# A change to a kernel

A Trainium2 kernel in raw Bass. Each change is traced through the code before it is run; then its result is given, and at the end why.

## The inputs

From the reference program:

~~~python
D_MODEL = 1024
BATCH = 1
SEQ = 256
DEPTH = 2
DEC_BATCH = 1
DEC_SEQ = 32
PAST_LEN = 512
CHUNK = 64
HEAD_DIM = 64
A_HEADS = 4
IDX_HEADS = 8
IDX_DIM = 32
TOPK_MAX = 256
B_GROUPS = 4
B_CHUNK = 128
C_HEADS = 4
D_HEADS = 4
BRANCH_WIDTH = 4 * HEAD_DIM
N_BRANCH = 4
D_FF = 2816
CONV_W = 3
Q_BLOCK = 128
ROPE_THETA = 10000.0
EPS = 1e-6
F_BIAS_INIT = 2.0
IN_SIZES = (A_HEADS * HEAD_DIM, A_HEADS * HEAD_DIM, A_HEADS * HEAD_DIM,
            IDX_HEADS * IDX_DIM, IDX_DIM, IDX_HEADS,
            B_GROUPS * HEAD_DIM, B_GROUPS * HEAD_DIM,
            C_HEADS * HEAD_DIM, C_HEADS * HEAD_DIM, C_HEADS * HEAD_DIM, C_HEADS,
            D_HEADS * HEAD_DIM, D_HEADS * HEAD_DIM, D_HEADS * HEAD_DIM)
IN_COLS = sum(IN_SIZES)
kernel_name = 'hybrid_streaming_encoder_step'
~~~

The reference program's inputs, by name, type and shape:

~~~text
x_prompt: float32 [1, 256, 1024]
x_sample: float32 [1, 32, 1024]
cache_a_k: float32 [2, 1, 512, 4, 64]
cache_a_v: float32 [2, 1, 512, 4, 64]
cache_a_kidx: float32 [2, 1, 512, 32]
cache_c_k: float32 [2, 1, 512, 4, 64]
cache_c_v: float32 [2, 1, 512, 4, 64]
cache_c_logf: float32 [2, 1, 512, 4]
cache_d_k: float32 [2, 1, 512, 4, 64]
cache_d_v: float32 [2, 1, 512, 4, 64]
state_ffn_conv: float32 [2, 1, 2, 5632]
c_prompt: float32 [1, 1024]
c_sample: float32 [1, 1024]
norm1_g: float32 [2, 1024]
norm2_g: float32 [2, 1024]
w_mod: float32 [2, 1024, 6144]
b_mod: float32 [2, 6144]
w_in: float32 [2, 1024, 3116]
f_bias: float32 [2, 4]
lnv_g: float32 [2, 256]
lnv_b: float32 [2, 256]
w_spatial: float32 [2, 4, 128, 128]
b_spatial: float32 [2, 4, 128]
w_branch: float32 [2, 4, 256, 1024]
w_gate: float32 [2, 1024, 4096]
b_gate: float32 [2, 4096]
w_out: float32 [2, 1024, 1024]
w_up: float32 [2, 1024, 5632]
w_conv: float32 [2, 3, 5632]
b_conv: float32 [2, 5632]
w_down: float32 [2, 2816, 1024]
final_g: float32 [1024]
~~~

## The kernel

This version passes the check below. Parts that the changes do not touch are left out, as marked.

~~~python
from contextlib import ExitStack
import concourse.bass as bass
from concourse import mybir
F32 = mybir.dt.float32
F32R = mybir.dt.float32r
ALU = mybir.AluOpType
ACT = mybir.ActivationFunctionType
X = mybir.AxisListType.X
P = 128
DM = 1024
DEPTH = 2
TP, TS = 256, 32
T = TP + TS
# ... lines 14 to 19 left out
KT = DM // P
FT = FF // P
# ... lines 22 to 36 left out
PIECE = 1024
NMOD = 48
MOD_A = 16
MOD_A_PAIRS, MOD_PAIRS = MOD_A // 2, NMOD // 2
MOD_B_PAIRS = MOD_PAIRS - MOD_A_PAIRS
MOD_BLOCKS = NMOD // 4
Q_IN, Q_GATE, Q_BRANCH, Q_OUT, Q_UP = 0, 26, 58, 66, 74
# ... lines 44 to 46 left out
IN_CHUNKS = ((0, 1), (1, 3), (3, 5), (5, 7), (7, 8), (8, 8))
# ... lines 48 to 96 left out
NSPLIT = Q_DOWN + KT * 3
NPIECE = NMOD + NSPLIT
RING = 4
AHEAD = 3
NI, NU = 6, 4
C_ID, C_ONE = 0, P
C_EPS = 2 * P
C_QS = C_EPS + 8
# ... lines 105 to 112 left out
NCONST = C_HALF + 2
# ... lines 114 to 116 left out
V_CB = V_CONV + 3 * 2 * FT
# ... lines 118 to 123 left out
CC = T + 2
GAP = 2 + TP
UPB, SILB, PRODB = 0, 4, 6
def encoder(nc, x_fm, mod_first, mod_vecs, c_fm, stream, vecs, consts, final_g, keys_t, vals, kidx_t, logf_past, w_sp_t,
            y_fm, o_proj, o_ki, o_vb, o_logf, o_conv):
    with ExitStack() as ctx:
# ... lines 130 to 142 left out
        raw, _, _ = place("raw", [P, RING, PIECE], F32)
        whi, _, _ = place("whi", [P, RING, PIECE], F32R)
        wlo, _, _ = place("wlo", [P, RING, PIECE], F32R)
        cst, _, _ = place("cst", [P, NCONST], F32)
        vec, _, _ = place("vec", [P, NVEC], F32)
        x, _, _ = place("x", [P, KT, T], F32)
        work, work_at, _ = place("work", [P, KT, T], F32)
        hh, _, _ = place("hh", [P, KT, CC], F32R)
        hl, _, _ = place("hl", [P, KT, CC], F32R)
        oh, _, _ = place("oh", [P, KT, CC], F32R)
        ol, _, _ = place("ol", [P, KT, CC], F32R)
# ... lines 154 to 161 left out
        first, _, n = place("first", [P, MOD_A, PIECE], F32, at=proj_at)
# ... lines 163 to 200 left out
        mod, _, _ = place("mod", [P, NMOD, 2], F32)
        mvec, _, _ = place("mvec", [P, DEPTH * NMV], F32)
        norm_a, _, _ = place("norm_a", [P, 2, KT, 2], F32)
# ... lines 204 to 206 left out
        rstd, _, _ = place("rstd", [P, T], F32)
        shifts, _, _ = place("shifts", [P, NI, 2], F32)
        ctx.enter_context(nc.sbuf_tensor("fence", [P, top[0] - base + 64], mybir.dt.uint8))
        ps = ctx.enter_context(nc.psum_tensor("ps", [P, 8, 512], F32))
        flat = ps[:].rearrange("p b n -> p (b n)")
        def sem(name):
            return ctx.enter_context(nc.semaphore(name))
        per_layer = {}
        def signal(name, n):
            per_layer[name] = n
            return sem(name)
        raw_loaded = [sem(f"raw_loaded{s}") for s in range(RING)]
        bank_free = [sem(f"bank_free{b}") for b in range(2)]
        TILES2 = (DOWN_TILE + KT) // 2
        start_loaded = sem("start_loaded")
        consts_loaded = sem("consts_loaded")
        y_stored = sem("y_stored")
        vecs_loaded = signal("vecs_loaded", 3 * 16)
        kix_loaded = signal("kix_loaded", 16)
        kv_d_loaded = signal("kv_d_loaded", 2 * 16)
        kv_c_loaded = signal("kv_c_loaded", 2 * 16)
        kv_a_loaded = signal("kv_a_loaded", 2 * 16)
# ... lines 229 to 234 stand in the diff
        hi_ready = signal("hi_ready", NSPLIT)
        lo_ready = signal("lo_ready", NSPLIT)
        piece_done = signal("piece_done", NSPLIT + 24)
        rows_taken = signal("rows_taken", 2)
        rows_turned = signal("rows_turned", 2)
        mod_ready = signal("mod_ready", 2)
        squared = signal("squared", 2 * KT)
        squares_added = signal("squares_added", 2 * KT)
        sums_ready = signal("sums_ready", 2)
        rstd_guess = signal("rstd_guess", 2)
        x_scaled = signal("x_scaled", 2 * KT)
        h_scaled = signal("h_scaled", 2 * KT)
        hh_ready = signal("hh_ready", 2 * KT)
        hl_ready = signal("hl_ready", 2 * KT)
        uh_ready = signal("uh_ready", 2 * KT)
        ul_ready = signal("ul_ready", 2 * KT)
        in_scaled = signal("in_scaled", NI)
# ... lines 252 to 315 left out
        fah_ready = signal("fah_ready", FT)
        fal_ready = signal("fal_ready", FT)
        c_ready, c_exp, c_sig = sem("c_ready"), sem("c_exp"), sem("c_sig")
        y_ready = sem("y_ready")
        fin = [sem(f"final{i}") for i in range(6)]
# ... lines 321 to 327 stand in the diff
            return l * n + ((n if k is None else k) + start_at.get(signal.name, 0))
        def taken(l, tiles):
            return l * TILES2 + (tiles + 1)
        def slot_for(l, piece):
            return (l * NSPLIT + piece) % RING
        def loaded(l, piece, more=0):
            at = l * NSPLIT + piece
            return more + 16 * sum(len(parts_of(n % NSPLIT)) for n in range(at % RING, at + 1, RING))
        def mod_pairs(l):
            return MOD_PAIRS if l + 1 < DEPTH else MOD_B_PAIRS
        act_own, dve_own = sem("act_own"), sem("dve_own")
# ... lines 339 to 344 left out
        def split_at(n):
            return [q for q in range(AHEAD, Q_OUT + AHEAD) if max(done(q - RING), 0) == n]
# ... lines 347 to 354 left out
        @block.sync
        def _(sp):
            rounds = stream.rearrange("l (r s) p n -> l r s p n", s=2)
            sp.dma_start(cmod[:, :, 0:2], c_fm).then_inc(c_loaded, 16)
# ... lines 359 to 369 stand in the diff
                        sp.dma_start(raw[:, slot + j, :], rounds[l, pair, j]).then_inc(raw_loaded[slot + j], 16)
                def load_piece(q):
                    slot = slot_for(l, q)
                    if l or q >= RING:
                        sp.wait_ge(lo_ready, upto(l, lo_ready, q - RING + 1))
                    for tile, a, e, c in parts_of(q):
                        o = raw[:, slot, c * P:(c + e - a) * P]
                        if tile[0] == "branch":
                            w = stream[l, NMOD + NIN + 4 * KT + 2 * BRANCHES[tile[1]] + tile[2] // 4]
                            n = tile[2] % 4 * P
                            sp.dma_start(o.rearrange("p (k n) -> p k n", n=P),
                                         w.rearrange("p (k n) -> p k n", k=2)[:, a:e, n:n + P]).then_inc(raw_loaded[slot], 16)
# ... lines 382 to 388 stand in the diff
                    sp.dma_start(fg[:], final_g).then_inc(consts_loaded, 16)
                sp.wait_ge(bank_free[0], taken(l, 0))
                sp.wait_ge(bank_free[1], taken(l, 0))
                sp.wait_ge(mod_ready, upto(l, mod_ready, 0))
# ... lines 393 to 395 left out
                def split_rounds(a, b, at):
                    with sp.Fori(0, (b - a) // 2) as r:
                        for i in range(2):
                            sp.wait_ge(lo_ready, upto(l, lo_ready, r * 4 + 2 * (a + i) - 2))
                            load(r * 2 + at // 2 + a + i, slot_for(l, 2 * (a + i)))
                def load_mod(n):
                    sp.wait_ge(mod_read, upto(l, mod_read, n))
# ... lines 403 to 406 left out
                for q in range(RING, Q_OUT):
# ... lines 408 to 426 left out
                    if q == first_store:
                        sp.wait_ge(roped, upto(l, roped))
                        sp.wait_ge(f_ready, upto(l, f_ready))
                        sp.sem_inc(settled, 1)
# ... lines 431 to 441 left out
            for k in range(0, KT, 2):
                sp.wait_ge(y_ready, k // 2 + 1)
                sp.dma_start(y_fm[:, k:k + 2, :], work[:, k:k + 2, :]).then_inc(y_stored, 16)
# ... lines 445 to 448 left out
        def _(pool):
            for s in (*bank_free, lo_ready, piece_done, tail_stored):
                pool.sem_inc(s, 1)
            for l in range(DEPTH):
                def low(slot, q):
                    pool.wait_ge(hi_ready, upto(l, hi_ready, q + 1))
                    nc.gpsimd.tensor_tensor(wlo[:, slot, :], raw[:, slot, :], whi[:, slot, :].bitcast(F32),
                                                  ALU.subtract).then_inc(lo_ready, 1)
                def lows(a, b):
                    n = (b - a) // RING
                    if n:
                        with pool.Fori(0, n) as r:
                            for j in range(RING):
                                low(slot_for(l, a + j), r * RING + (a + j))
                    for q in range(a + n * RING, b):
                        low(slot_for(l, q), q)
                def norm_low(n, a=0, b=KT):
                    high, dst, src, w = (hh, hl, work, T) if n == 1 else (oh, ol, hup, CC)
                    for k in range(a, b):
                        pool.wait_ge(hh_ready, upto(l, hh_ready, (n - 1) * KT + k + 1))
                        nc.gpsimd.tensor_tensor(dst[:, k, 0:w], src[:, k, :], high[:, k, 0:w].bitcast(F32),
                                                ALU.subtract).then_inc(hl_ready, 1)
                def lows_and_norm(q, n, steps):
                    for pieces, a, b in steps:
                        lows(q, q + pieces)
                        q += pieces
                        norm_low(n, a, b)
# ... lines 476 to 485 stand in the diff
        @block.tensor
        def _(pe):
            mm = nc.tensor.matmul
            ident = cst[:, C_ID:C_ID + P]
# ... lines 490 to 492 left out
            def mod_quad(bank, j, half, pieces):
                for g in range(4):
                    at = 32 * (4 * half + g)
                    i = mm(ps[32 * g:32 * g + 32, bank, :], cpad[:, at + 30 - 2 * j:at + 62 - 2 * j],
                           pieces[g // 2][:, (g % 2) * 512:(g % 2 + 1) * 512], start=(j + half == 0), stop=True,
                           skip_group_check=True)
                i.then_inc(mod_read, 1)
            def mod_turn(bank, blocks, taken_rows):
                pe.wait_ge(rows_taken, taken_rows)
                for m in range(4):
                    i = mm(ps[:, bank, m * 32:m * 32 + 2 * blocks], mod_rows[:, m * P:(m + 1) * P],
                           sel[:, 0:2 * blocks], start=True, stop=True, skip_group_check=True)
                i.then_inc(rows_turned, 1)
            def sum_squares(l, n):
# ... lines 507 to 519 stand in the diff
                    m = n - MOD_B_PAIRS
                    if m == 0:
                        pe.wait_ge(mod_ready, upto(l, mod_ready, 1))
                    k = n if m < 0 else m
                    mod_quad(MOD_BANK, k // 2, k % 2, [mraw[:, i, :] for i in range(2)])
                def product(out, slot, wcols, terms, ready=None, before=0):
                    n = len(terms)
                    for i, (k, high, low) in enumerate(terms):
                        if ready is not None:
                            pe.wait_ge(ready, upto(l, ready, before + i + 1))
                        a, b = k * P * wcols[0] + wcols[1] * P, k * P * wcols[0] + wcols[1] * P + P
                        mm(out, whi[:, slot, a:b], high, start=(i == 0 and wcols[2]), stop=False)
                        mm(out, whi[:, slot, a:b], low, start=False, stop=False)
                        last = mm(out, wlo[:, slot, a:b], high, start=False, stop=(i == n - 1 and wcols[3]))
                    return last
                h_terms = [(k, hh[:, k, 0:T], hl[:, k, 0:T]) for k in range(KT)]
# ... lines 536 to 543 left out
                def mixer_tile(n, out, terms, ready=None):
                    for i, (high, low) in enumerate(terms):
                        q, c = divmod(CHUNK0[n] + i, KT)
                        if i == 0 or c == 0:
                            pe.wait_ge(lo_ready, upto(l, lo_ready, q + 1))
# ... lines 549 to 554 left out
                    last.then_inc(piece_done, 1)
                pe.wait_ge(mod_ready, upto(l, mod_ready, 0))
                pe.sem_inc(settled, 1)
                def swap(n):
# ... lines 559 to 561 left out
                    pe.wait_ge(bank_free[t % 2], taken(l, t // 2 + 1))
# ... lines 563 to 569 left out
                    mm(ps[:, SWAP_BANK[n], 0:T], cst[:, perm:perm + P], proj[:, t, :], start=True, stop=True).then_inc(swapped, 1)
# ... lines 571 to 684 left out
                def sample_logits(n, k_t):
# ... lines 686 to 690 left out
                    else:
                        pe.wait_ge(kv_a_loaded, upto(l, kv_a_loaded))
                        pe.sem_inc(settled, 1)
# ... lines 694 to 746 left out
                def attend(n, k, q_t, k_t, v_t):
                    if k == 0:
                        pe.wait_ge(probs_tok, upto(l, probs_tok, 4 * n))
                        pe.wait_ge(roped, upto(l, roped))
                        pe.sem_inc(settled, 1)
# ... lines 752 to 773 left out
                def branch_tile(q):
# ... lines 775 to 778 left out
                    if j < 0:
                        pe.wait_ge(bank_free[TURN0[q] % 2], taken(l, TURN0[q] // 2))
# ... lines 781 to 786 left out
                    mixer_tile(q, ps[:, branch_bank(q), 0:T],
                               [(oh[:, 2 * i + k, 0:T], ol[:, 2 * i + k, 0:T]) for k in range(2)])
                for q, tile in enumerate(TILES):
                    if tile[0] == "branch":
                        if late(tile) >= 0:
                            branch_tile(q)
                        continue
                    t = slot_of(tile)
                    if l == 0 and t == 1:
                        continue
                    if l == 0 and t == 0:
                        pe.wait_ge(lo_ready, upto(l, lo_ready, 2))
                        for b in range(2):
                            pe.wait_ge(bank_free[b], taken(l, 0))
                        for k, high, low in h_terms:
                            pe.wait_ge(hl_ready, upto(l, hl_ready, k + 1))
                            for b in range(2):
                                i = product(ps[:, b, 0:T], b, (1, 0, k == 0, k == KT - 1), [(k, high, low)])
# ... lines 805 to 815 stand in the diff
                        i.then_inc(piece_done, 1)
# ... lines 817 to 823 stand in the diff
                        swap(n)
                    if t == 6:
                        pe.wait_ge(bank_free[MISC % 2], taken(l, MISC // 2 + 1))
                        for b, (a, n) in enumerate(((0, P), (P, P), (TP, TS))):
                            i = mm(ps[0:n, 7, 8 * b:8 * b + IH], proj[WROW:WROW + IH, MISC, a:a + n],
# ... lines 829 to 833 left out
                    if t == 8:
                        pe.wait_ge(w_read, upto(l, w_read))
                        mm(ps[:, 7, 32:32 + IH], cst[0:TS, C_REP:C_REP + P], small[0:TS, 32:40], start=True, stop=True).then_inc(w_spread, 1)
# ... lines 837 to 850 left out
                    if t == 19:
                        pe.wait_ge(scored, upto(l, scored))
                        pe.wait_ge(bank_free[0], taken(l, NIN // 2 - 5))
                        pe.wait_ge(bank_free[1], taken(l, NIN // 2 - 5))
                        pe.sem_inc(settled, 1)
# ... lines 856 to 897 left out
                for m in range(KT):
                    t = OUT_TILE + m
                    pe.wait_ge(lo_ready, upto(l, lo_ready, Q_OUT + m + 1))
                    pe.wait_ge(bank_free[t % 2], taken(l, t // 2))
                    product(ps[:, t % 2, 0:T], slot_for(l, Q_OUT + m), (1, 0, True, True), merged_terms,
                            merged_l if m == 0 else None).then_inc(piece_done, 1)
                def up_piece(slot, q, bank, convolved_tiles, ready=None):
                    pe.wait_ge(lo_ready, upto(l, lo_ready, q + 1))
                    if convolved_tiles is not None:
                        pe.wait_ge(convolved, upto(l, convolved, convolved_tiles))
                    product(ps[:, bank, 2:2 + CC], slot, (1, 0, True, True), up_terms, ready, KT).then_inc(piece_done, 1)
                for j in range(NU):
                    pe.wait_ge(lo_ready, upto(l, lo_ready, Q_UP + j + 1))
# ... lines 911 to 916 left out
                    i.then_inc(piece_done, 1)
                pe.wait_ge(pads_ready, upto(l, pads_ready, 2))
                def up_highs_first(slot, q, bank, convolved_tiles, ready=None):
                    o = ps[:, bank, 2:2 + CC]
                    pe.wait_ge(hi_ready, upto(l, hi_ready, q + 1))
# ... lines 922 to 928 left out
                    pe.wait_ge(lo_ready, upto(l, lo_ready, q + 1))
                    for k, high, low in up_terms:
                        i = mm(o, wlo[:, slot, k * P:(k + 1) * P], high, start=False, stop=(k == KT - 1))
                    i.then_inc(piece_done, 1)
# ... lines 933 to 938 left out
                pe.sem_inc(settled, 1)
                for m in range(KT):
                    k0 = 0
                    t = DOWN_TILE + m
                    pe.wait_ge(bank_free[t % 2], taken(l, t // 2))
                    for c in range(3):
                        n = 3 * m + c
                        pe.wait_ge(lo_ready, upto(l, lo_ready, Q_DOWN + n + 1))
# ... lines 947 to 949 left out
                        product(ps[:, t % 2, 0:CC], slot_for(l, Q_DOWN + n), (1, 0, c == 0, c == 2), terms).then_inc(piece_done, 1)
                        k0 += DOWN_SPLIT[c]
            pe.wait_ge(squares_added, upto(DEPTH, squares_added, -1))
            mm(ps[:, 7, 0:T], cst[:, C_ONE:C_ONE + P], work[:, 0, :], start=True, stop=False)
            pe.wait_ge(squared, upto(DEPTH, squared, 0))
            mm(ps[:, 7, 0:T], cst[:, C_ONE:C_ONE + P], work[:, KT - 1, :], start=False, stop=True).then_inc(sums_ready, 1)
        @block.scalar
        def _(act):
            A = nc.scalar.activation
            eps = cst[:, C_EPS:C_EPS + 1]
            def exp_and_log():
                nc.scalar.preload_act_table_set("natural_log_exp_and_others")
            exp_and_log()
            act.wait_ge(c_loaded, 16)
            A(cmod[:, :, 2:4], cmod[:, :, 0:2], ACT.Exp, scale=-1.0).then_inc(c_exp, 1)
            act.wait_ge(x_loaded, 16)
# ... lines 966 to 972 stand in the diff
                    ins.then_inc(act_own, 1)
                    act.wait_ge(act_own, count[0] + at)
                def high(q):
                    slot = slot_for(l, q)
                    act.wait_ge(raw_loaded[slot], loaded(l, q))
                    if l or q >= RING:
                        act.wait_ge(piece_done, upto(l, piece_done, done(q - RING)))
                    else:
                        act.wait_ge(piece_done, upto(l, piece_done, 0))
                    A(whi[:, slot, :], raw[:, slot, :], ACT.Copy).then_inc(hi_ready, 1)
                def high_in_loop(r, q, k, step):
                    slot = slot_for(l, q)
                    act.wait_ge(raw_loaded[slot], loaded(l, q, r * (16 * step // RING)))
                    act.wait_ge(piece_done, upto(l, piece_done, r * step + k))
                    A(whi[:, slot, :], raw[:, slot, :], ACT.Copy).then_inc(hi_ready, 1)
# ... lines 988 to 994 left out
                def square(m, tile):
                    act.wait_ge(bank_free[tile % 2], taken(l, tile // 2 + 1))
                    A(work[:, m, :] if m else ps[:, 7, 0:T], x[:, m, :], ACT.Square).then_inc(squared, 1)
                def u_high(n, m):
                    u = oh if n == 1 else hh
                    for g, (a, b, o) in enumerate(((0, TP, 0), (TP, T, TP + 2))):
                        i = A(u[:, m, o:o + b - a], x[:, m, a:b], ACT.Copy, scale=norm_a[:, n - 1, m, g:g + 1])
                    i.then_inc(uh_ready, 1)
                def root(n):
                    act.wait_ge(sums_ready, upto(l, sums_ready, n))
                    in_order(A(rstd[:], ps[:, 7, 0:T], ACT.Ln, scale=1.0 / DM, bias=eps))
                    A(rstd[:], rstd[:], ACT.Exp, scale=-0.5).then_inc(rstd_guess, 1)
                def norm_high(n, a, b):
                    h, src, w = (hh, work, T) if n == 1 else (oh, hup, CC)
                    for k in range(a, b):
# ... lines 1010 to 1034 stand in the diff
                def take_gate(q, b, m):
                    g, t = KT * b + m, TURN0[q]
                    act.wait_ge(piece_done, upto(l, piece_done, q + 1))
                    if g - GB >= KT:
                        act.wait_ge(weighted, upto(l, weighted, g - GB - KT + 1))
                    elif g >= GB:
                        n = TURN0[branch_no(g - GB)]
                        act.wait_ge(bank_free[n % 2], taken(l, n // 2 + 1))
                    v = V_GATE + KT * BRANCHES[b] + m
                    A(gb[:, g % GB, :], ps[:, t % 2, 0:T], ACT.Sigmoid if g in DIRECT else ACT.Identity,
                      bias=vec[:, v:v + 1]).then_inc(bank_free[t % 2], 1)
                def sigmoid(a, b):
                    for g in (b - 2, b - 1):
                        n = TURN0[gate_no(g)]
                        act.wait_ge(bank_free[n % 2], taken(l, n // 2 + 1))
# ... lines 1050 to 1053 left out
                def rows_out(sample_bank, taken_out):
                    A(vt[:, 0:2, :], ps[:, 4, :].rearrange("p (c n) -> p c n", c=2), ACT.Copy)
                    A(vt[0:TS, 2, :], ps[0:TS, sample_bank, 0:256], ACT.Copy).then_inc(taken_out, 1)
                def soft_log(out, in_, logged):
                    in_order(A(out, in_, ACT.Abs))
                    in_order(A(out, out, ACT.Exp, scale=-1.0))
                    A(out, out, ACT.Ln, bias=1.0).then_inc(logged, 1)
# ... lines 1061 to 1070 left out
                def z_weights(h):
# ... lines 1072 to 1074 left out
                    A(d_wt[:, h % 2, :], ps[:, 2 + h % 2, :], ACT.Exp).then_inc(wt_ready, 1)
                def take_out(j, t):
                    A(oh[:, t, 0:T], ps[:, 6 + j, 0:T], ACT.Copy).then_inc(oh_ready, 1)
# ... lines 1078 to 1123 left out
                    if k == 10:
                        act.wait_ge(pv_done, upto(l, pv_done, 4 * n + 4))
                        for j in range(2):
                            take_out(j, 4 * (1 - n) + j)
                def merged_high(m):
# ... lines 1129 to 1135 stand in the diff
                        if tile[1] == NB - 1 and tile[2] + 1 in LAST_GROUPS.values():
                            group = {e: a for a, e in LAST_GROUPS.items()}[tile[2] + 1]
                            for m in range(group, tile[2] + 1):
                                merged_high(m)
                        continue
# ... lines 1141 to 1146 left out
                    if t == 8:
                        act.wait_ge(bank_free[0], taken(l, (BV + 2) // 2))
                        act.wait_ge(bank_free[1], taken(l, (BV + 2) // 2))
# ... lines 1150 to 1154 left out
                    if t == 13:
                        act.wait_ge(var_ready, upto(l, var_ready))
                        in_order(A(rstd[:], ps[:, 7, 0:T], ACT.Ln, scale=1.0 / 256, bias=eps))
                        A(rstd[:], rstd[:], ACT.Exp, scale=-0.5).then_inc(b_guess, 1)
                    if t == 14:
# ... lines 1160 to 1163 left out
                        A(fx, fx, ACT.Ln, bias=1.0).then_inc(f_log, 1)
# ... lines 1165 to 1181 left out
                    if t == 24:
                        act.wait_ge(znew_logw, upto(l, znew_logw))
                        A(d_new[:, 1, :].rearrange("p (b n) -> p b n", b=2), znew, ACT.Exp).then_inc(wnew_ready, 1)
# ... lines 1185 to 1198 left out
                        attend(0, t - 32, CQ)
                    if 42 < t <= 52:
                        attend(1, t - 42, AQ)
                    if t in BULK:
                        sigmoid(*BULK[t])
# ... lines 1204 to 1210 stand in the diff
                high(Q_OUT + AHEAD)
                act.wait_ge(merged_l, upto(l, merged_l))
                u_shift(2)
                for m in range(KT):
                    square(m, OUT_TILE + m)
                    u_high(2, m)
                    high(Q_OUT + m + 1 + AHEAD)
                    if m == 3:
                        exp_and_log()
                root(2)
                nc.scalar.preload_act_table_set("silu_and_others")
                def shift_up(j):
                    act.wait_ge(up_scaled, upto(l, up_scaled, j + 1))
                    for g, (a, n) in enumerate(((2, TP), (4 + TP, TS))):
# ... lines 1225 to 1232 left out
                def up_tile(p, odd, g, r):
# ... lines 1234 to 1241 left out
                    bank = up_bank(u) if r is None and p == 0 else UPB + u
                    A(conv[:, u, :], ps[:, bank, 2:2 + CC], ACT.Identity, scale=vec[:, at(V_CONV + 2 * 2 * FT + g * FT)],
                      bias=vec[:, at(V_CB + g * FT)])
                    ends = ps[:, bank:bank + 1, TP:TP + 68].rearrange("p o (s c) -> p o s c", s=2)[:, :, :, 0:2]
                    A(tail[:, at(g * FT)], ends, ACT.Copy).then_inc(tap_ready, 1)
# ... lines 1247 to 1254 left out
                def product_high(p, odd):
                    act.wait_ge(product_ready, upto(l, product_ready, p + 1))
                    A(fah[:, bass.ds(p, 1), :] if not isinstance(p, int) else fah[:, p:p + 1, :],
                            ps[:, PRODB + odd:PRODB + odd + 1, 0:CC], ACT.Copy).then_inc(fah_ready, 1)
# ... lines 1259 to 1294 left out
            act.wait_ge(sums_ready, upto(DEPTH, sums_ready, 1))
            A(rstd[:], ps[:, 7, 0:T], ACT.Ln, scale=1.0 / DM, bias=eps).then_inc(fin[2], 1)
            act.wait_ge(fin[2], 1)
            A(rstd[:], rstd[:], ACT.Exp, scale=-0.5).then_inc(fin[3], 1)
        @block.vector
        def _(dve):
# ... lines 1301 to 1308 left out
            V.tensor_tensor(cpad[:].rearrange("p (k n) -> p k n", n=32)[:, 0:KT, 30:32], cs, cmod[:, :, 0:2], ALU.mult).then_inc(c_sig, 1)
# ... lines 1310 to 1314 left out
            def add_square(l, n, k):
                at = (n - 2) * KT + k + 1
                dve.wait_ge(squared, upto(l, squared, at))
                if k == 0:
                    dve.sem_inc(squares_added, 1)
# ... lines 1320 to 1324 left out
            def mod_take(bank, pairs_read):
                dve.wait_ge(mod_read, pairs_read)
                V.tensor_copy(mod_rows[:], ps[:, bank, :]).then_inc(rows_taken, 1)
            def mod_add(bank, turned_rows, m0, blocks, at):
                dve.wait_ge(rows_turned, turned_rows)
                for m in range(4):
                    tiles = slice(m0 + m, m0 + 4 * blocks, 4)
                    i = V.tensor_tensor(mod[:, tiles, :],
                                        ps[:, bank, m * 32:m * 32 + 2 * blocks].rearrange("p (j g) -> p j g", g=2),
                                        mvec[:, at + m:at + 4 * blocks:4].unsqueeze(2).broadcast_to([P, blocks, 2]), ALU.add)
                i.then_inc(mod_ready, 1)
            def norm_scale(link, n, scale_at, g_at):
                link(V.tensor_scalar(norm_a[:, n], mod[:, scale_at:scale_at + KT, :], 1.0, None, ALU.add))
                link(V.tensor_tensor(norm_a[:, n], norm_a[:, n], mvec[:, g_at].unsqueeze(2).broadcast_to([P, KT, 2]), ALU.mult))
            dve.wait_ge(start_loaded, 16 * 2)
            quarter = lambda g: cst[:, C_ID + 32 * g:C_ID + 32 * g + 32]
# ... lines 1341 to 1344 left out
            V.tensor_reduce(quarters[:], cst[:, C_ID:C_ID + P].rearrange("p (g n) -> p g n", g=4), X, ALU.add).then_inc(c_ready, 1)
            dve.wait_ge(c_ready, 7)
            links = [7]
            def first_link(ins):
                links[0] += 1
                ins.then_inc(c_ready, 1)
                dve.wait_ge(c_ready, links[0])
            for k in range(KT):
# ... lines 1353 to 1367 stand in the diff
                    count[0] += 1
                    ins.then_inc(dve_own, 1)
                    dve.wait_ge(dve_own, count[0] + at)
                def affine(n, k, scaled):
                    for g, (a, b) in enumerate(((0, TP), (TP, T))):
                        o = work[:, k, a:b] if n == 1 else hup[:, k, a + 2 * g:b + 2 * g]
                        i = V.tensor_scalar(o, scaled[:, a:b], norm_a[:, n - 1, k, g:g + 1],
                                            mod[:, 24 * (n - 1) + k, g:g + 1], ALU.mult, ALU.add)
                    i.then_inc(h_scaled, 1)
                def normed(n, a, b):
                    half = [ps[:, bank, 2:2 + T] for bank in (6, 2 if n == 1 else 1)]
                    at = (n - 1) * KT
                    for k in range(a, b + 1):
                        if k < b:
                            if k > 1:
                                dve.wait_ge(h_scaled, upto(l, h_scaled, at + k - 1))
                            V.tensor_tensor(half[k % 2], x[:, k, :], ps[:, 7, 0:T], ALU.mult).then_inc(x_scaled, 1)
                        if k > a:
                            dve.wait_ge(x_scaled, upto(l, x_scaled, at + k))
                            affine(n, k - 1, half[(k - 1) % 2])
                def scale_tile(t, bank, at, scale):
                    dve.wait_ge(piece_done, upto(l, piece_done, done(t)))
                    j = t if t < Q_OUT else t - Q_UP
                    gap = ps[:, bank, at + TP:at + TP + 2]
                    if scale is None:
                        in_order(V.tensor_copy(shifts[:, j, :], gap))
                        st = V_ST + 2 * (j % 2) * FT + j // 2 * 2
                        V.tensor_copy(gap, vec[:, st:st + 2]).then_inc(state_in, 1)
                    else:
                        V.tensor_scalar(shifts[:, j, :], gap, scale, None, ALU.mult)
                    for a, b, c in ((0, TP, at), (TP, T, at + TP + 2)):
                        o = ps[:, bank, c:c + b - a]
                        i = V.tensor_tensor(o, o, rstd[:, a:b], ALU.mult)
                    i.then_inc(in_scaled if t < Q_OUT else up_scaled, 1)
                def add_back(m, tile, gate_at, cols):
# ... lines 1403 to 1405 left out
                    i.then_inc(bank_free[tile % 2], 1)
                def u_low(n, m, tile):
                    dve.wait_ge(bank_free[tile % 2], taken(l, tile // 2 + 1))
                    if m:
                        dve.wait_ge(ul_ready, upto(l, ul_ready, (2 - n) * KT + m))
                    in_order(V.tensor_copy(ps[:, 6, 0:T], x[:, m, :]))
# ... lines 1412 to 1415 left out
                    dve.wait_ge(uh_ready, upto(l, uh_ready, (2 - n) * KT + m + 1))
                    uh, ul = (oh, ol) if n == 1 else (hh, hl)
                    if m == 0:
                        V.tensor_tensor(ul[:, :, TP:TP + 2], mod[:, 24 * (n - 1):24 * (n - 1) + KT, :],
                                        uh[:, :, TP:TP + 2].bitcast(F32), ALU.subtract)
                    for g, (a, b, o) in enumerate(((0, TP, 0), (TP, T, TP + 2))):
# ... lines 1422 to 1446 stand in the diff
                    dve.wait_ge(swapped, upto(l, swapped, n + 1))
                    V.tensor_tensor(ps[:, b, 0:T], ps[:, b, 0:T], cst[:, sin:sin + T], ALU.mult)
                    in_order(V.tensor_tensor(scr[:, n % 2, :], proj[:, t, :], cst[:, cos:cos + T], ALU.mult))
                    V.tensor_tensor(proj[:, t, :], ps[:, b, 0:T], scr[:, n % 2, :], ALU.add).then_inc(roped, 1)
                parts = ((0, P, P), (P, 2 * P, P), (3 * P, PAST + TS, TS))
                def add_score(n):
# ... lines 1453 to 1458 left out
                    if h == 0:
                        V.tensor_scalar(s, d, w, None, ALU.mult).then_inc(scored, 1)
                    else:
                        dve.wait_ge(scored, upto(l, scored, n))
                        V.scalar_tensor_tensor(s, d, w, s, ALU.mult, ALU.add).then_inc(scored, 1)
                def choose(c, rounds, last=False):
# ... lines 1465 to 1467 left out
                    for _ in range(rounds):
                        dve.sem_inc(settled, 1)
                        in_order(V.max(best, s))
                        dve.sem_inc(settled, 1)
                        in_order(V.match_replace(s, best, s, TAKEN))
                    if last:
                        V.tensor_scalar(s, s, 0.5 * (TAKEN + INADMISSIBLE), MASKED, ALU.is_gt, ALU.mult).then_inc(chosen, 1)
                def take_low(j, t, k):
                    dve.wait_ge(oh_ready, upto(l, oh_ready, k + 1))
                    V.tensor_tensor(ol[:, t, 0:T], ps[:, 6 + j, 0:T], oh[:, t, 0:T].bitcast(F32), ALU.subtract).then_inc(ol_ready, 1)
# ... lines 1478 to 1802 left out
            count = [0]
# ... lines 1804 to 1814 left out
def _constants(np):
# ... lines 1816 to 1818 left out
    for at, width in ((C_PA, HD), (C_PI, IDX)):
        half = width // 2
# ... lines 1821 to 1832 left out
    for width, cos_at, sin_at in ((HD, C_COSA, C_SINA), (IDX, C_COSI, C_SINI)):
        half = width // 2
# ... lines 1835 to 1849 left out
def _layout(np, a):
# ... lines 1851 to 1856 left out
    mod = np.stack([w.reshape(4, 2, P, MOD_BLOCKS, 512).transpose(3, 0, 2, 1, 4).reshape(NMOD, P, PIECE)
# ... lines 1858 to 1862 left out
    stream = np.zeros((DEPTH, NPIECE, P, PIECE), np.float32)
# ... lines 1864 to 1889 left out
        stream[l] = np.concatenate([s[:NIN], mod[l, MOD_A:], mod[(l + 1) % DEPTH, :MOD_A], s[NIN:]])
# ... lines 1891 to 1932 left out
~~~

## The check

Each version is built for the chip and then run in the instruction-level simulator with its race detector on. The run must end, and the outputs must be finite and agree with the reference within bounds. A version can fail by a data race, a semaphore race, a deadlock, NaN or inf, wrong values, a read of memory that it has not written, or a refusal by the build. The simulator fills memory that was never written with NaN and refuses most reads of bytes that still belong to an earlier tile.

## Change 1, to the kernel above

~~~diff
--- before.py
+++ after.py
@@ -229,6 +229,8 @@
         proj_stored = signal("proj_stored", N_PROJ_STORES * 16)
         tail_stored = signal("tail_stored", 16)
         first_loaded = [sem(f"first_loaded{i}") for i in range(MOD_A_PAIRS)]
+        scale_known = sem("scale_known")
+        first_gap = sem("first_gap")
         c_loaded, x_loaded = sem("c_loaded"), sem("x_loaded")
         mod_loaded = signal("mod_loaded", 2 * 16 * MOD_PAIRS)
         mod_read = signal("mod_read", MOD_PAIRS)
@@ -321,7 +323,7 @@
         start_at = {"lo_ready": 1, "piece_done": 1, "tail_stored": 1}
         start_at["squared"] = KT
         start_at["squares_added"] = KT
-        start_at.update(mod_read=MOD_A_PAIRS, rows_taken=1, rows_turned=1, mod_ready=1)
+        start_at.update(mod_read=MOD_A_PAIRS, rows_taken=2, rows_turned=2, mod_ready=2, uh_ready=KT, ul_ready=KT)
         settled = sem("settled")
         def upto(l, signal, k=None):
             n = per_layer[signal.name]
@@ -359,11 +361,13 @@
             def load_first(a, b):
                 for i in range(a, b):
                     sp.dma_start(first[:, i, :], mod_first[i]).then_inc(first_loaded[i // 2], 16)
-            load_first(0, 8)
             sp.dma_start(x[:], x_fm).then_inc(x_loaded, 16)
             sp.dma_start(cst[:, 0:EARLY_CONST], consts[:, 0:EARLY_CONST]).then_inc(start_loaded, 16)
             sp.dma_start(mvec[:], mod_vecs[:, 0:DEPTH * NMV]).then_inc(start_loaded, 16)
-            load_first(8, MOD_A)
+            load_first(MOD_A // 2, MOD_A)
+            load_first(0, 5)
+            sp.dma_start(raw[:, 0, :], stream[0, 0]).then_inc(raw_loaded[0], 16)
+            load_first(5, MOD_A // 2)
             for l in range(DEPTH):
                 def load(pair, slot):
                     for j in range(2):
@@ -382,7 +386,7 @@
                         else:
                             w = stream[l, stream_of(q) if tile[0] == "piece" else NMOD + NIN + KT * BRANCHES[tile[1]] + tile[2]]
                             sp.dma_start(o, w[:, a * P:e * P]).then_inc(raw_loaded[slot], 16)
-                for q in range(RING if l == 0 else 2 * RING):
+                for q in range(1 - l, RING + RING * l):
                     load_piece(q)
                 if l == 0:
                     sp.dma_start(cst[:, EARLY_CONST:], consts[:, EARLY_CONST:]).then_inc(consts_loaded, 16)
@@ -476,10 +480,8 @@
                         pool.sem_inc(settled, 1)
                     return q
                 if l == 0:
-                    pool.wait_ge(hl_ready, upto(l, hl_ready, KT))
-                    q = Q_IN + 2
-                else:
-                    q = lows_and_norm(Q_IN + AHEAD, 1, ((3, 0, 1), (1, 1, 4), (1, 4, KT)))
+                    lows(Q_IN, Q_IN + AHEAD)
+                q = lows_and_norm(Q_IN + AHEAD, 1, ((3, 0, 1), (1, 1, 4), (1, 4, KT)))
                 lows(q, Q_UP + AHEAD)
                 q = lows_and_norm(Q_UP + AHEAD, 2, ((2, 0, KT),))
                 lows(q, NSPLIT + (AHEAD if l + 1 < DEPTH else 0))
@@ -507,13 +509,15 @@
                 pe.wait_ge(squares_added, upto(l, squares_added, (n - 1) * KT))
                 mm(ps[:, 7, 0:T], cst[:, C_ONE:C_ONE + P], work[:, 0, :], start=True, stop=True).then_inc(sums_ready, 1)
             pe.wait_ge(c_sig, 1)
-            for n in range(MOD_A_PAIRS):
-                if n == 5:
-                    pe.wait_ge(start_loaded, 16 * 2)
-                    sum_squares(0, 1)
-                pe.wait_ge(first_loaded[n], 16 * 2)
-                mod_quad(0, n // 2, n % 2, [first[:, 2 * n + i, :] for i in range(2)])
-            mod_turn(0, MOD_A // 4, 1)
+            half = MOD_A_PAIRS // 2
+            for bank, pairs in enumerate((range(half, MOD_A_PAIRS), range(half))):
+                for i, n in enumerate(pairs):
+                    if (bank, i) == (0, 2):
+                        pe.wait_ge(start_loaded, 16 * 2)
+                        sum_squares(0, 1)
+                    pe.wait_ge(first_loaded[n], 16 * 2)
+                    mod_quad(bank, i // 2, i % 2, [first[:, 2 * n + c, :] for c in range(2)])
+                mod_turn(bank, half // 2, bank + 1)
             for l in range(DEPTH):
                 def mod_pair(n):
                     pe.wait_ge(mod_loaded, upto(l, mod_loaded, 32 * (n + 1)))
@@ -805,11 +809,14 @@
                                 if k == KT - 1:
                                     i.then_inc(piece_done, 1)
                         continue
-                    if l and t < NI:
+                    if t < NI:
                         pe.wait_ge(lo_ready, upto(l, lo_ready, q + 1))
                         pe.wait_ge(bank_free[t % 2], taken(l, t // 2))
                         o = ps[:, t % 2, 0:CC]
-                        if t == 0:
+                        if l == 0 and t == 0:
+                            pe.wait_ge(ul_ready, upto(0, ul_ready, 0))
+                            pe.wait_ge(first_gap, 2)
+                        if l and t == 0:
                             i = first_tile(o, slot_for(l, q), 1)
                         else:
                             i = product(o, slot_for(l, q), (1, 0, True, True), u_terms[1])
@@ -817,7 +824,7 @@
                     else:
                         pe.wait_ge(bank_free[TURN0[q] % 2], taken(l, TURN0[q] // 2))
                         mixer_tile(q, ps[:, TURN0[q] % 2, 0:T], [(hh[:, k, 0:T], hl[:, k, 0:T]) for k in range(KT)],
-                                   hl_ready if l and t == NI else None)
+                                   hl_ready if t == NI else None)
                     if TILES[q + 1:q + 2] and TILES[q + 1][0] == "branch" and late(TILES[q + 1]) < 0:
                         branch_tile(q + 1)
                     for n in SWAP_AT.get(t, ()):
@@ -966,7 +973,16 @@
             for k in range(KT):
                 A(work[:, k, :] if k else ps[:, 7, 0:T], x[:, k, :], ACT.Square).then_inc(squared, 1)
             act.wait_ge(start_loaded, 16 * 2)
-            count = [0]
+            act.wait_ge(sums_ready, 1)
+            A(rstd[:], ps[:, 7, 0:T], ACT.Ln, scale=1.0 / DM, bias=eps).then_inc(act_own, 1)
+            act.wait_ge(act_own, 1)
+            A(rstd[:], rstd[:], ACT.Exp, scale=-0.5).then_inc(rstd_guess, 1)
+            act.wait_ge(scale_known, 1)
+            for k in range(KT):
+                for g, (a, b, o) in enumerate(((0, TP, 0), (TP, T, TP + 2))):
+                    i = A(oh[:, k, o:o + b - a], x[:, k, a:b], ACT.Copy, scale=norm_a[:, 0, k, g:g + 1])
+                i.then_inc(uh_ready, 1)
+            count = [1]
             for l in range(DEPTH):
                 def in_order(ins, at=0):
                     count[0] += 1
@@ -1010,25 +1026,27 @@
                         act.wait_ge(h_scaled, upto(l, h_scaled, (n - 1) * KT + k + 1))
                         A(h[:, k, 0:w], src[:, k, :], ACT.Copy).then_inc(hh_ready, 1)
                 def take_scaled(t):
-                    act.wait_ge(in_scaled, upto(l - 1, in_scaled, t + 1))
+                    act.wait_ge(in_scaled, upto(l, in_scaled, t + 1))
                     for g, (a, b, c) in enumerate(((0, TP, 0), (TP, T, TP + 2))):
                         i = A(proj[:, t, a:b], ps[:, t % 2, c:c + b - a], ACT.Identity, scale=cst[:, C_QS + t:C_QS + t + 1],
                               bias=shifts[:, t, g:g + 1])
                     i.then_inc(bank_free[t % 2], 1)
                 if l == 0:
-                    root(1)
-                    for q in range(AHEAD):
+                    high(0)
+                    high(1)
+                    act.wait_ge(mod_ready, upto(0, mod_ready, 0))
+                    A(oh[:, :, TP:TP + 2], mod[:, 0:KT, :], ACT.Copy).then_inc(first_gap, 1)
+                    for q in range(2, AHEAD + 2):
                         high(q)
-                    norm_high(1, 0, KT)
                 else:
                     high(AHEAD)
                     root(1)
                     high(AHEAD + 1)
-                    for t in range(NI):
-                        take_scaled(t)
-                        if t + 2 < NI:
-                            high(AHEAD + t + 2)
-                        norm_high(1, *IN_CHUNKS[t])
+                for t in range(NI):
+                    take_scaled(t)
+                    if t + 2 < NI:
+                        high(AHEAD + t + 2)
+                    norm_high(1, *IN_CHUNKS[t])
                 def take_proj(t, bank):
                     act.wait_ge(piece_done, upto(l, piece_done, t + 1))
                     A(proj[:, t, :], ps[:, bank, 0:T], ACT.Copy, scale=cst[:, C_QS + t:C_QS + t + 1]).then_inc(bank_free[bank], 1)
@@ -1129,7 +1147,7 @@
                     act.wait_ge(merged, upto(l, merged, m + 1))
                     A(oh[:, MERGED_AT[m], 0:T], ps[:, branch_bank(branch_no(KT * (NB - 1) + m)), 0:T], ACT.Copy).then_inc(merged_h, 1)
                 for q, tile in enumerate(TILES):
-                    if l == 0 or q >= NI:
+                    if q >= NI:
                         for p in split_at(q):
                             high(p)
                     if tile[0] == "branch":
@@ -1204,7 +1222,7 @@
                     if t == 33:
                         act.wait_ge(f_ready, upto(l, f_ready))
                     if tile[0] == "in":
-                        if l == 0 or t >= NI:
+                        if t >= NI:
                             take_proj(t, t % 2)
                     else:
                         take_gate(q, *tile[1:])
@@ -1353,15 +1371,22 @@
                 add_square(0, 1, k)
             dve.wait_ge(rstd_guess, upto(0, rstd_guess, 1))
             newton(first_link, DM)
-            for k in range(KT):
-                V.tensor_tensor(work[:, k, :], x[:, k, :], rstd[:], ALU.mult).then_inc(x_scaled, 1)
-            mod_take(0, MOD_A_PAIRS)
-            for q in range(2):
-                dve.wait_ge(hi_ready, upto(0, hi_ready, q + 1))
-                V.tensor_tensor(wlo[:, q, :], raw[:, q, :], whi[:, q, :].bitcast(F32), ALU.subtract).then_inc(lo_ready, 1)
-            mod_add(0, 1, 0, MOD_A // 4, 0)
+            mod_take(0, MOD_A_PAIRS // 2)
+            mod_add(0, 1, KT, MOD_A // 8, KT)
             dve.wait_ge(mod_ready, 1)
             norm_scale(first_link, 0, KT, slice(M_G1, M_G1 + KT))
+            dve.sem_inc(scale_known, 1)
+            for k in range(KT):
+                dve.wait_ge(uh_ready, k + 1)
+                for g, (a, b, o) in enumerate(((0, TP, 0), (TP, T, TP + 2))):
+                    i = V.scalar_tensor_tensor(ol[:, k, o:o + b - a], x[:, k, a:b], norm_a[:, 0, k, g:g + 1],
+                                               oh[:, k, o:o + b - a].bitcast(F32), ALU.mult, ALU.subtract)
+                i.then_inc(ul_ready, 1)
+            mod_take(1, MOD_A_PAIRS)
+            mod_add(1, 2, 0, MOD_A // 8, 0)
+            dve.wait_ge(mod_ready, 2)
+            dve.wait_ge(first_gap, 1)
+            V.tensor_tensor(ol[:, :, TP:TP + 2], mod[:, 0:KT, :], oh[:, :, TP:TP + 2].bitcast(F32), ALU.subtract).then_inc(first_gap, 1)
             count = [0]
             for l in range(DEPTH):
                 def in_order(ins, at=0):
@@ -1422,25 +1447,16 @@
                         i = V.scalar_tensor_tensor(ul[:, m, o:o + b - a], ps[:, 6, a:b], norm_a[:, n - 1, m, g:g + 1],
                                                    uh[:, m, o:o + b - a].bitcast(F32), ALU.mult, ALU.subtract)
                     i.then_inc(ul_ready, 1)
-                def first_low(k):
-                    dve.wait_ge(hh_ready, upto(l, hh_ready, k + 1))
-                    V.tensor_tensor(hl[:, k, 0:T], work[:, k, :], hh[:, k, 0:T].bitcast(F32), ALU.subtract).then_inc(hl_ready, 1)
                 if l == 0:
-                    for k in range(KT):
-                        dve.wait_ge(x_scaled, upto(l, x_scaled, k + 1))
-                        affine(1, k, work[:, k, :])
-                        if k:
-                            first_low(k - 1)
-                    first_low(KT - 1)
                     dve.wait_ge(consts_loaded, 16 * 2)
                 else:
                     dve.wait_ge(rstd_guess, upto(l, rstd_guess, 1))
                     newton(in_order, DM)
-                    for t in range(NI):
-                        scale_tile(t, t % 2, 0, cst[:, C_QS + t:C_QS + t + 1])
-                        if t == 0:
-                            in_order(V.tensor_copy(ps[:, 7, 0:T], rstd[:]))
-                        normed(1, *IN_CHUNKS[t])
+                for t in range(NI):
+                    scale_tile(t, t % 2, 0, cst[:, C_QS + t:C_QS + t + 1])
+                    if t == 0:
+                        in_order(V.tensor_copy(ps[:, 7, 0:T], rstd[:]))
+                    normed(1, *IN_CHUNKS[t])
                 def rotate(n):
                     t, b = ROPED[n], SWAP_BANK[n]
                     cos, sin = (C_COSI, C_SINI) if n < ROPED_EARLY else (C_COSA, C_SINA)
~~~

### Trace

1. Hunks in order.
 - Semaphores: adds `scale_known` and `first_gap`.
 - `start_at`: rows_taken, rows_turned and mod_ready go to 2; uh_ready and ul_ready get KT = 8.
 - SP start: x, constants and mvec are loaded first, then first[8:16], first[0:5], raw slot 0, first[5:8].
 - SP loads: layer 0 runs `load_piece` for 1..3, layer 1 for 0..7.
 - Pool: layer 0 does `lows(0, 3)`, then the same `lows_and_norm` as layer 1.
 - PE start: the modulation is split, pairs 4..7 into bank 0 and pairs 0..3 into bank 1, each with a `mod_turn`.
 - PE tiles: `if l and t < NI` becomes `if t < NI`, with waits on ul_ready and first_gap for layer 0, t = 0; the `hl_ready` argument is now given at t == NI in both layers.
 - ACT start: rstd guess, and `oh` from x times norm_a. ACT layer 0: four-step start, then the `take_scaled`/`norm_high` loop in both layers; `split_at` and `take_proj` skip the first NI tiles.
 - DVE start: two-stage mod, `ol`, the gap columns. DVE layer 0: `scale_tile`/`normed` in both layers; `first_low`, the `work` scaling and two DVE lows are removed.

2. Does raw slot 0 still get one load? The start issues `raw[:, 0, :]` with `raw_loaded[0]` +16, and `load_piece` begins at q = 1 - 0 = 1. So piece 0 is loaded once, and `loaded(0, 0)` is 16 if `parts_of(0)` has one part; that function is left out. For l = 1 the range is 0..7, as before. No disagreement is visible.

3. Do the modulation counts fit? half = 4. Bank 0: n = 4..7, i = 0..3, `mod_quad(0, i // 2, i % 2, ...)`, with start at i = 0; mod_read reaches 4. DVE `mod_take(0, 4)` gives rows_taken 1, and PE `mod_turn(0, 2, 1)` gives rows_turned 1. `mod_add(0, 1, KT, 2, KT)` uses slice(8+m, 16, 4), two tiles for each m, from mvec[8+m:16:4]. mod_ready is 1. Bank 1: n = 0..3, mod_read 8, rows_taken 2, rows_turned 2, tiles 0..7, mod_ready 2. `mod_rows` is rewritten by the second `mod_take` only after DVE waited for rows_turned 1, so the first turn has finished reading it. All four start values agree with these counts.

4. Can the prologue on ACT and DVE run through? ACT waits sums_ready 1, which comes from `sum_squares(0, 1)` inside bank 0's loop at i = 2, after squares_added KT. Then rstd_guess goes to DVE's `newton`. DVE does mod_take, mod_add and norm_scale, then `sem_inc(scale_known)`. The last `first_link` has waited for its own write of norm_a, so the increment follows it. ACT writes `oh[:, k]` and increments uh_ready; DVE waits k + 1 and writes `ol[:, k]`. ul_ready ends at 8, and `upto(0, ul_ready, 0)` = 0 + 0 + 8 = 8. There is no cycle here.

5. Does the gap pair close? ACT does high(0), high(1), waits mod_ready 2, and copies mod into `oh[:, :, TP:TP + 2]`, making first_gap 1. DVE waits first_gap 1, subtracts, and makes it 2. DVE's own increment follows its wait, so only ACT's can meet the wait for 1. Both banks have been read by DVE before first_gap 2.

6. Which PE code runs for l = 0, t = 0? The hunk at 805 changes only the lines below this block of the printed kernel:
 `if l == 0 and t == 1: continue`
 `if l == 0 and t == 0:` ... `pe.wait_ge(hl_ready, upto(l, hl_ready, k + 1))` ... `product(ps[:, b, 0:T], b, ...)`, ending in the diff's context lines `if k == KT - 1: i.then_inc(piece_done, 1)` and `continue`.
 The hunk headers agree that nothing was removed between: the hunk at 507 starts at 509 and adds two lines (13 to 15), and the next maps 805 to 809, an offset of 4. So the old block is still there, and it ends in `continue`. The new branch with ul_ready and first_gap is never reached for t = 0 in layer 0, and t = 1 is skipped before it.

7. What does the old block wait for? First lo_ready, `upto(0, lo_ready, 2)` = 3: Pool's initial 1 plus low(0) and low(1). ACT's high(0) and high(1) allow that. Then bank_free 1, which Pool gives. Then, for k = 0, hl_ready ≥ 1, since hl_ready has no printed `start_at` entry.

8. Who increments hl_ready in layer 0? DVE's `first_low` did; it is removed. Pool's `norm_low(1, 0, 1)` remains, and needs hh_ready 1. That comes from ACT `norm_high(1, 0, 1)`, which runs after `take_scaled(0)`, which waits in_scaled 1, and needs h_scaled 1 as well. Both come from DVE: `scale_tile(0)` begins with `dve.wait_ge(piece_done, upto(l, piece_done, done(t)))`. `done` is left out, but its name and `take_proj`'s `t + 1` fit done(0) = 1, thus piece_done ≥ 2. Pool's start gives 1; PE's first increment comes only after the old block's last k. So PE waits for hl_ready, which waits through Pool and ACT for in_scaled, which waits for PE's piece_done.

9. Does the conclusion hang on done(0)? ACT closes a second loop: high(4) is in `range(2, AHEAD + 2)` = 2, 3, 4, and waits `done(q - RING)` = done(0). Pool's `lows(3, 6)` needs hi_ready for pieces 4 and 5 before norm_low(0). Piece 5 is made at t = 0 of the loop, after in_scaled 1, and waits done(1). For these waits to pass with no PE tile finished, done(1) would have to be 0, and then layer 1 would scale banks that PE had not yet filled. The cycle stands.

10. Is anything met earlier? The reads of x, norm_a, mod, oh and raw slots that the change adds to the prologue are each behind a wait. The overlap of `first` with proj itself matters only once ACT writes proj in `take_scaled`, which is never reached. The operands of the added `scalar_tensor_tensor` are SBUF tensors starting at partition 0, which the Trainium skill's quadrant rule on VectorE inputs accepts. No race shows in the printed prologue.

11. Forecast: the start-up runs, SP fills the ring, then PE stops at hl_ready 1 in layer 0, tile 0, with ACT at high(4), Pool at hi_ready 5 and DVE at piece_done 2. This happens on every schedule, so the run should end as a deadlock.

Verdict before the run: it deadlocks (chance of passing: 3 in 100).

### Result

The version deadlocked.

~~~text
DeadlockException: Deadlock detected!
simulate(): machine quiescent with 58 timeline(s) still parked — deadlock:
  core 0 I-1000: parked on SemWait { wait: SyncWait { sync_type: semaphore, id: 143, ant_name: Some("hl_ready"), wait_mode: sem_ge_imm, wait_value: Some(1), wait_reg: None }, receive_overhead_ns: 29 }
  core 0 I-10019: parked on SemWait { wait: SyncWait { sync_type: semaphore, id: 132, ant_name: Some("piece_done"), wait_mode: sem_ge_imm, wait_value: Some(2), wait_reg: None }, receive_overhead_ns: 7 }
[cut]
~~~

## Trying a fix

Steps 6 to 8 found it: `hl_ready` at 1 is the old layer 0 block's first wait, `piece_done` at 2 a wait for its tile. The message is cut there. The repair must delete both old branches, so tiles 0 and 1 reach `if t < NI:`.

~~~diff
--- before.py
+++ after.py
@@ -797,17 +797,4 @@
                         continue
                     t = slot_of(tile)
-                    if l == 0 and t == 1:
-                        continue
-                    if l == 0 and t == 0:
-                        pe.wait_ge(lo_ready, upto(l, lo_ready, 2))
-                        for b in range(2):
-                            pe.wait_ge(bank_free[b], taken(l, 0))
-                        for k, high, low in h_terms:
-                            pe.wait_ge(hl_ready, upto(l, hl_ready, k + 1))
-                            for b in range(2):
-                                i = product(ps[:, b, 0:T], b, (1, 0, k == 0, k == KT - 1), [(k, high, low)])
-                                if k == KT - 1:
-                                    i.then_inc(piece_done, 1)
-                        continue
                     if t < NI:
                         pe.wait_ge(lo_ready, upto(l, lo_ready, q + 1))
~~~

Tile 0 then waits for `lo_ready` 2, `ul_ready` 8 and `first_gap` 2, none of which needs a finished tile, and its product raises `piece_done` to 2. Tile 1 follows with one more increment, so the total stays the same. `first_gap` 2 also puts both banks' modulation reads before the new writes. The risk lies in left-out lines: `u_terms`, other waits on `in_scaled`, and what `first` overlaps. Layer 1 already uses this path, so a pass is likely. Chance of passing: 85 in 100.

The patched version passed the check.

The run confirms that both layers finish with tiles 0 and 1 on the shared path; the patched version was not run on a chip. The patch cures the fault and gives up nothing of the change. The wait for `hl_ready` at 1 is the old block's first wait on that semaphore; its waits for `lo_ready` and `bank_free` come before it. "Layer 1 already uses this path" holds for tiles 1 to 5; its tile 0 goes to `first_tile`, so the direct product for tile 0 is new in layer 0. The left-out lines behind `u_terms` remain unread, and no hunk was tested alone.

## Why change 1 failed

A wait needs an increment that does not itself depend on the wait having passed; the code shows this rule. Before the change, DVE's `first_low` raised hl_ready from x, rstd, the modulation and ACT's `hh`, with no finished tile needed, so the special block for layer 0 was safe. A chip would hang too: the Trainium skill's page "Debugging Trainium Hangs" counts an unsatisfiable set of semaphore waits as a cause.

The trace in hindsight. The forecast was right, and steps 6 to 8 decided it.

Recounted: lo_ready 1 + 2 = 3, ul_ready 0 + 8 = 8, mod_read 4 then 8.

Steps 8 and 9 rested on `done`, which is left out; the parked wait for piece_done 2 fits done(0) = 1. Step 2 left `parts_of` open; the patched version passed, which fits one load for piece 0. The message names no engine and is cut, so it does not show which of ACT and DVE is parked at piece_done 2, nor Pool's position in step 11. The pass also bears out steps 3 to 5, whose counts the deadlocked run did not settle in full.

To carry over. When a change moves one case of a loop onto another path and removes the producer of a semaphore, check whether the consumer's old special-case branch, its wait and its `continue` are gone too. If they stay, trace who still raises that semaphore, and whether that increment can come before the wait has passed.
